# A change to a kernel

A Trainium2 kernel in Tile. Each change is traced through the code before it is run; then its result is given, and at the end why.

## The inputs

From the reference program:

~~~python
D_MODEL = 1024
BATCH = 1
SEQ = 512
DEPTH = 1
D_PLE = 256
M_HEADS = 4
M_QK = 128
M_V = 256
M_WIDTH = M_HEADS * M_V
M_CHUNK = 64
CONV_W = 4
A_HEADS = 8
A_DH = 64
A_WIDTH = A_HEADS * A_DH
IDX_HEADS = 8
IDX_DH = 64
TOPK_MAX = 256
Q_BLOCK = 128
REL_BUCKETS = 32
REL_MAX_DIST = 128
D_MIX = M_WIDTH + A_WIDTH
EPS = 1e-6
PROJ_SIZES = [
    M_HEADS * M_QK,
    M_HEADS * M_QK,
    M_WIDTH,
    M_WIDTH,
    M_WIDTH,
    2 * M_HEADS,
    A_WIDTH,
    A_WIDTH,
    A_WIDTH,
    A_WIDTH,
    IDX_HEADS * IDX_DH,
    IDX_DH,
    IDX_HEADS,
]
PROJ_TOTAL = int(sum(PROJ_SIZES))
SPLIT_POINTS = [int(v) for v in np.cumsum(PROJ_SIZES)[:-1]]
kernel_name = "hybrid_mlstm_dsa_parallel_heads"
_drawn_inputs = setup_inputs
def setup_inputs(seed: int = 0) -> dict:
    key = jax.random.key(seed)
    ks = jax.random.split(key, 16)
    f32 = jnp.float32
    x = jax.random.normal(ks[0], (BATCH, SEQ, D_MODEL), f32)
    p = jax.random.normal(ks[1], (DEPTH, BATCH, SEQ, D_PLE), f32)
    w_in = jax.random.normal(ks[2], (DEPTH, D_MODEL, PROJ_TOTAL), f32) * D_MODEL ** -0.5
    i_bias = 0.1 * jax.random.normal(ks[3], (DEPTH, M_HEADS), f32)
    f_bias = jnp.linspace(3.0, 6.0, M_HEADS, dtype=f32)[None] + 0.1 * jax.random.normal(ks[4], (DEPTH, M_HEADS), f32)
    b_gate = jnp.concatenate([i_bias, f_bias], axis=-1)
    conv_w = jax.random.normal(ks[5], (DEPTH, CONV_W, 2 * M_HEADS * M_QK), f32) * CONV_W ** -0.5
    w_out = jax.random.normal(ks[6], (DEPTH, D_MIX, D_MODEL), f32) * D_MIX ** -0.5
    norm_in = 1.0 + 0.1 * jax.random.normal(ks[7], (DEPTH, D_MODEL), f32)
    m_norm = 1.0 + 0.1 * jax.random.normal(ks[8], (DEPTH, M_WIDTH), f32)
    rel_bias = 0.5 * jax.random.normal(ks[9], (REL_BUCKETS, A_HEADS), f32)
    w_ple = jax.random.normal(ks[10], (DEPTH, D_PLE, D_MODEL), f32) * D_PLE ** -0.5
    w_ple_gate = jax.random.normal(ks[11], (DEPTH, D_MODEL, D_MODEL), f32) * D_MODEL ** -0.5
    norm_final = 1.0 + 0.1 * jax.random.normal(ks[12], (D_MODEL,), f32)
    return {"x": x, "p": p, "w_in": w_in, "b_gate": b_gate, "conv_w": conv_w, "w_out": w_out,
            "norm_in": norm_in, "m_norm": m_norm, "rel_bias": rel_bias, "w_ple": w_ple,
            "w_ple_gate": w_ple_gate, "norm_final": norm_final}
def setup_inputs(seed=0):
    import zlib
    import numpy as np
    out = dict(_drawn_inputs(seed))
    spreads = {}
    factors = {}
    for name, (base, spread) in spreads.items():
        noise = np.random.default_rng([zlib.crc32(name.encode()), seed]).standard_normal(out[name].shape)
        drawn = base * np.exp(spread * noise) if base else spread * noise
        out[name] = __import__('jax').numpy.asarray(drawn.astype(out[name].dtype))
    for name, factor in factors.items():
        out[name] = (out[name] * factor).astype(out[name].dtype)
    return out
~~~

## The kernel

This version passes the check below.

~~~python
import heapq
import math
from contextlib import ExitStack
from itertools import chain
import numpy as np
import concourse.bass as bass
import concourse.tile as tile
from concourse import mybir
from concourse.masks import make_identity
from concourse._compat import with_exitstack
F32 = mybir.dt.float32
F32R = mybir.dt.float32r
AF = mybir.ActivationFunctionType
OP = mybir.AluOpType
PSUM = bass.MemoryType.PSUM
DRAM = bass.MemoryType.DRAM
P = 128
S = 512
D = 1024
NT = S // P
KT = D // P
MH, MQK, MV = 4, 128, 256
AH, DH = 8, 64
IH, IDH = 8, 64
TOPK = min(256, S // 4)
BUCKETS, MAXDIST = 32, 128
DPLE = 256
EPS = 1e-6
NTMP, NHM, NKEEP = 7, 3, 37
COST_SC, COST_CV, COST_TK, COST_MX, RATE_M, RATE_A = 1.2, 1.6, 2.0, 2.0, 3.5, 3.9
SPLITP = range(40, 62, 2)
NR, NW, NS = 3, 4, 1
QK0 = 10
POOLW = (0, 1, 2)
SW = 1664
BIG = 1e30
C_MQ, C_MK, C_MV, C_MO, C_MZ = 0, 512, 1024, 2048, 3072
C_IF = 4096
C_AQ, C_AK, C_AV, C_AZ = 4104, 4616, 5128, 5640
C_IQ, C_IK, C_IW = 6152, 6664, 6728
@with_exitstack
def block_kernel(ctx: ExitStack, tc: tile.TileContext, x, p, w_in, b_gate, conv_w, w_out, norm_in,
                 m_norm, rel_bias, w_ple, w_ple_gate, norm_final, buckets, out):
    nc = tc.nc
    V, A, G, T = nc.vector, nc.scalar, nc.gpsimd, nc.tensor
    def pool(name, bufs=1, space=None):
        kw = {} if space is None else {"space": space}
        return ctx.enter_context(tc.tile_pool(name=name, bufs=bufs, **kw))
    cp = pool("const")
    wp = pool("weights")
    sp = pool("slots")
    dp = pool("scratch", space=DRAM)
    pp = pool("psum", space=PSUM)
    def urgent():
        return tc.high_priority(offset=4000)
    def slot(tag, bufs, dtype=F32, shape=(P, S), name=None):
        return sp.tile(list(shape), dtype, tag=tag, bufs=bufs, name=name or tag)
    def tmp(name, dtype=F32, shape=(P, S)):
        return slot("t", NTMP, dtype, shape, name)
    def keep(name, dtype=F32, shape=(P, S)):
        return slot("L", NKEEP, dtype, shape, name)
    def mm_bank(name):
        return pp.tile([P, S], F32, tag="mm", bufs=4, name=name)
    def x_bank(name, shape=(P, S)):
        return pp.tile(list(shape), F32, tag="x", bufs=4, name=name)
    def col(name, n=1, bufs=1):
        return cp.tile([P, n], F32, tag=name, bufs=bufs, name=name)
    def f(ap):
        return ap.bitcast(F32)
    xs = [[keep(f"x{i}_{c}") for c in range(2)] for i in range(NT)]
    with urgent():
        for i in range(NT):
            for c in range(2):
                nc.sync.dma_start(xs[i][c], x[0, i * P:(i + 1) * P, c * S:(c + 1) * S])
    vrows = cp.tile([48, P], F32, name="vrows")
    with urgent():
        nc.gpsimd.dma_start(vrows[0:8, :], norm_in[0].rearrange("(k p) -> k p", p=P))
        nc.gpsimd.dma_start(vrows[8:16, :], m_norm[0].rearrange("(k p) -> k p", p=P))
        nc.gpsimd.dma_start(vrows[16:48, :], conv_w[0].rearrange("j (k p) -> (j k) p", p=P))
    ident = cp.tile([P, P], F32, name="ident")
    make_identity(nc, ident)
    neghalf = col("neghalf", 16)
    G.memset(neghalf, -0.5)
    vcols = cp.tile([P, 56], F32, name="vcols")
    def g_in(kt):
        return vcols[:, kt:kt + 1]
    def g_m4(c):
        return vcols[:, 48 + c:49 + c]
    def cw(j, c):
        return vcols[:, 16 + 8 * j + c:17 + 8 * j + c]
    uH = sp.tile([P, KT, S], F32R, tag="uH", bufs=1, name="uH")
    uL = sp.tile([P, KT, S], F32R, tag="uL", bufs=1, name="uL")
    ss = cp.tile([P, NT, 4], F32, name="ss")
    KP = 2
    plan, loaded, ready, count = [], {}, {}, [0, 0, 0]
    def slab(src, k0, nk, cols):
        plan.append(([src[k0 * P:(k0 + nk) * P, c:c + m] for c, m in cols], nk))
    def load(k):
        srcs, nk = plan[k]
        n = sum(src.shape[1] for src in srcs)
        raw = wp.tile([P, KP * S], F32, tag="raw", bufs=NR, name="raw")[:, 0:nk * n].rearrange("p (k n) -> p k n", n=n)
        o = 0
        for src in srcs:
            m = src.shape[1]
            nc.sync.dma_start(raw[:, :, o:o + m], src.rearrange("(k p) c -> p k c", p=P))
            o += m
        loaded[k] = raw
    def split(k):
        raw = loaded.pop(k)
        nk, n = raw.shape[1:]
        h = wp.tile([P, KP * S], F32R, tag="wh", bufs=NW, name="wh")[:, 0:nk * n].rearrange("p (k n) -> p k n", n=n)
        l = wp.tile([P, KP * S], F32R, tag="wl", bufs=NW, name="wl")[:, 0:nk * n].rearrange("p (k n) -> p k n", n=n)
        ready[k] = h, l
        halves = [slice(0, nk // 2), slice(nk // 2, nk)]
        jobs.extend((k, A.activation, (h[:, q, :], raw[:, q, :], AF.Copy)) for q in halves)
        E = G if k in SPLITP else V
        jobs.extend((k, E.tensor_tensor, (l[:, q, :], raw[:, q, :], f(h)[:, q, :], OP.subtract)) for q in halves)
    jobs = []
    def work():
        k, fn, args = jobs.pop(0)
        fn(*args)
        if (not jobs or jobs[0][0] != k) and count[0] < len(plan):
            load(count[0])
            count[0] += 1
    def feed(k):
        while count[1] < min(k + NS + 1, len(plan)):
            split(count[1])
            count[1] += 1
        while jobs and jobs[0][0] <= k:
            work()
    def piece():
        k = count[2]
        feed(k)
        count[2] += 1
        return ready.pop(k)
    back, credit, clock, due, pace = [], [0.0], [0], [], [1.0]
    def later(n, fn, *args):
        heapq.heappush(due, (clock[0] + n, len(order), fn, args))
        order.append(None)
    order = []
    def tick():
        clock[0] += 1
        if jobs:
            work()
        while due and due[0][0] <= clock[0]:
            _, _, fn, args = heapq.heappop(due)
            fn(*args)
        credit[0] += pace[0]
        while back and credit[0] >= 0.0:
            g = back[0]
            cost = next(g, None)
            if cost is None:
                back.remove(g)
            else:
                credit[0] -= cost
        if not back:
            credit[0] = 0.0
    def pair(b):
        return [(C_AK + P * b, P), (C_AQ + P * b, P)]
    for cols in ([(C_IQ, S)], [(C_MQ, S)], [(C_MK, S)], [(C_MV, S)], [(C_MV + S, S)], [(C_MO, S)], [(C_MZ, S)],
                 [(C_MO + S, S)], [(C_MZ + S, S)], pair(0), [(C_AV, S)], pair(1), pair(2), pair(3), [(C_AZ, S)]):
        nk = KP * S // sum(m for _, m in cols)
        for k0 in range(0, KT, nk):
            slab(w_in[0], k0, nk, cols)
    for half in (range(0, 8, KP), range(8, 12, KP)):
        for c in range(2):
            for k0 in half:
                slab(w_out[0], k0, KP, [(c * S, S)])
    for c in range(2):
        slab(w_ple[0], 0, 2, [(c * S, S)])
        for k0 in range(0, KT, KP):
            slab(w_ple_gate[0], k0, KP, [(c * S, S)])
    def dense_fm(nb, evac, tok0=0, name="fm"):
        nt = S - tok0
        banks = [mm_bank(f"{name}{b}") for b in range(nb)]
        k0 = 0
        while k0 < KT:
            h, l = piece()
            nk = h.shape[1]
            for b in range(nb):
                bs = slice(b * P, (b + 1) * P)
                for k in range(nk):
                    kt = k0 + k
                    T.matmul(banks[b][:, 0:nt], h[:, k, bs], uH[:, kt, tok0:], start=(kt == 0), stop=False)
                    T.matmul(banks[b][:, 0:nt], h[:, k, bs], uL[:, kt, tok0:], start=False, stop=False)
                    T.matmul(banks[b][:, 0:nt], l[:, k, bs], uH[:, kt, tok0:], start=False, stop=(kt == KT - 1))
                    if kt == KT - 1:
                        evac(b, banks[b])
                    tick()
                    yield
            k0 += nk
    def dense_tm(aH, aL, kts, evac, name="tm", late=False):
        banks = [mm_bank(f"{name}{i}") for i in range(NT)]
        for k0 in range(0, len(kts), KP):
            sub = kts[k0:k0 + KP]
            h, l = piece()
            steps = [(i, k) for i in range(NT) for k in range(KP)]
            if late and k0 + KP >= len(kts):
                steps.sort(key=lambda t: t[1])
            for i, k in steps:
                kt = sub[k]
                first = k0 + k == 0
                last = k0 + k == len(kts) - 1
                T.matmul(banks[i], aH(kt, i), h[:, k, :], start=first, stop=False)
                T.matmul(banks[i], aH(kt, i), l[:, k, :], start=False, stop=False)
                T.matmul(banks[i], aL(kt, i), h[:, k, :], start=False, stop=last)
                if last:
                    evac(i, banks[i])
                tick()
                yield
    def run(*gens):
        for g in gens:
            for _ in g:
                pass
    def weave(main, fill, rate):
        due = 0.0
        for k, _ in enumerate(main):
            due += rate(k)
            while due >= 1.0:
                due -= 1.0
                next(fill, None)
        run(fill)
    def u_h(kt, i):
        return uH[:, kt, i * P:(i + 1) * P]
    def u_l(kt, i):
        return uL[:, kt, i * P:(i + 1) * P]
    gb = cp.tile([P, 2], F32, name="gb")
    G.memset(gb[:, 0:1], 0.0)
    G.memset(gb[:, 1:2], 1.0)
    G.memset(gb[64:72, 1:2], float(IH) ** -0.5)
    NM = 108
    wv = w_in[0].rearrange("(k p) c -> p k c", p=P)
    qi, iqp, iqw, xt = {}, {}, {}, {}
    def evac_iq(b, ps):
        n = S - P
        half = [slice(0, 64), slice(64, 128)]
        for s in range(2):
            t = qi[2 * b + s] = keep(f"qi{2 * b + s}", F32R, (P, n))
            A.activation(t[half[s], :], ps[half[s], 0:n], AF.Copy, scale=IDH ** -0.5)
        for s in range(2):
            t = qi[2 * b + s]
            V.scalar_tensor_tensor(t[half[1 - s], :], ps[half[s], 0:n], IDH ** -0.5, f(t[half[s], :]),
                                   op0=OP.mult, op1=OP.subtract)
    def iq_step(b, kt):
        h, l = iqw[kt // KP]
        k, bs, n = kt % KP, slice(b * P, (b + 1) * P), S - P
        if b not in iqp:
            iqp[b] = mm_bank(f"iq{b}")
        T.matmul(iqp[b][:, 0:n], h[:, k, bs], uH[:, kt, P:], start=(kt == 0), stop=False)
        T.matmul(iqp[b][:, 0:n], l[:, k, bs], uH[:, kt, P:], start=False, stop=False)
        T.matmul(iqp[b][:, 0:n], h[:, k, bs], uL[:, kt, P:], start=False, stop=(kt == KT - 1))
    def misc_step(kt):
        T.matmul(mps[0:NM, :], mh[:, kt, :], uH[:, kt, :], start=(kt == 0), stop=False)
        T.matmul(mps[0:NM, :], ml[:, kt, :], uH[:, kt, :], start=False, stop=False)
        T.matmul(mps[0:NM, :], mh[:, kt, :], uL[:, kt, :], start=False, stop=(kt == KT - 1))
    def turn(kt, i):
        T.transpose(xt[kt][:, i * P:(i + 1) * P], xs[i][kt // 4][:, (kt % 4) * P:(kt % 4 + 1) * P], ident)
    def spread(i):
        T.transpose(rps[:, i * P:(i + 1) * P], ss[:, i, 3:4].to_broadcast([P, P]), ident)
    def weights(kt):
        q, k = kt // KP, kt % KP
        if k == 0:
            iqw[q] = [wp.tile([P, KP, S], F32R, tag=t, bufs=NW, name=t) for t in ("wh", "wl")]
        h, l = iqw[q]
        A.activation(h[:, k, :], loaded[q][:, k, :], AF.Copy)
        (G if kt in POOLW else V).tensor_tensor(l[:, k, :], loaded[q][:, k, :], f(h)[:, k, :], OP.subtract)
    us = {}
    def scaled(kt):
        us[kt] = tmp("u")
        V.scalar_tensor_tensor(us[kt], xt[kt], g_in(kt), rB, op0=OP.mult, op1=OP.mult)
    def high(kt):
        A.activation(uH[:, kt, :], us[kt], AF.Copy)
    def low(kt):
        V.tensor_tensor(uL[:, kt, :], us.pop(kt), f(uH[:, kt, :]), OP.subtract)
    load(0)
    load(1)
    EN = mybir.EngineType
    with tc.manual_schedule(engines={EN.PE, EN.DVE, EN.Activation, EN.Pool}):
        for kt in range(4):
            xt[kt] = mm_bank(f"xt{kt}")
        vps = x_bank("vps")
        xt[4], xt[5] = x_bank("xt4"), x_bank("xt5")
        rps = x_bank("rps")
        for i in range(NT):
            if i == 3:
                T.transpose(vps[:, 0:48], vrows, ident[0:48, 0:48])
                V.tensor_copy(vcols[:, 0:48], vps[:, 0:48])
                V.tensor_scalar(vcols[:, 48:56], vcols[:, 8:16], 0.25, None, op0=OP.mult)
            for kt in range(4):
                turn(kt, i)
            for c in range(2):
                junk = tmp("junk")
                A.activation(junk, xs[i][c], AF.Square, scale=D ** -0.5, accum_out=ss[:, i, c:c + 1])
            V.scalar_tensor_tensor(ss[:, i, 2:3], ss[:, i, 0:1], EPS, ss[:, i, 1:2], op0=OP.add, op1=OP.add)
            G.tensor_tensor(ss[:, i, 3:4], ss[:, i, 2:3], neghalf[:, 0:1], OP.pow)
        for i in range(3):
            spread(i)
        weights(0)
        turn(4, 0)
        turn(4, 1)
        turn(4, 2)
        spread(3)
        turn(4, 3)
        for i in range(NT):
            turn(5, i)
        rB = tmp("rB")
        A.activation(rB, rps, AF.Copy)
        xt[6] = x_bank("xt6")
        for i in range(NT):
            turn(6, i)
        for kt in range(KT):
            if kt == 0:
                scaled(0)
                scaled(1)
            high(kt)
            low(kt)
            if kt < KT - 1:
                weights(kt + 1)
            if kt < KT - 2:
                scaled(kt + 2)
            if kt == 0:
                mraw = wp.tile([P, KT, 80], F32, tag="raw", bufs=NR, name="mraw")
                nc.sync.dma_start(mraw[:, :, 0:72], wv[:, :, C_IK:C_IK + 72])
                nc.sync.dma_start(mraw[:, :, 72:80], wv[:, :, C_IF:C_IF + 8])
                nc.sync.dma_start(gb[72:76, 0:1], b_gate[0, 0:4].rearrange("(h o) -> h o", o=1))
                nc.sync.dma_start(gb[104:108, 0:1], b_gate[0, 4:8].rearrange("(h o) -> h o", o=1))
                load(2)
                load(3)
            if kt == 3:
                mh = wp.tile([P, KT, NM], F32R, tag="wh", bufs=NW, name="mh")
                ml = wp.tile([P, KT, NM], F32R, tag="wl", bufs=NW, name="ml")
                G.memset(f(mh)[:, :, 76:104], 0.0)
                G.memset(f(ml)[:, :, 76:104], 0.0)
                for a, b, n in ((0, 0, 76), (104, 76, 4)):
                    A.activation(mh[:, :, a:a + n], mraw[:, :, b:b + n], AF.Copy)
                    G.tensor_tensor(ml[:, :, a:a + n], mraw[:, :, b:b + n], f(mh)[:, :, a:a + n], OP.subtract)
            if kt == 7:
                feed(5)
            for b in range(min(kt + 1, 4)):
                for k in range(kt if b < kt or kt >= 4 else 0, kt + 1):
                    iq_step(b, k)
            if kt == 2:
                xt[7] = x_bank("xt7")
                for i in range(NT):
                    turn(7, i)
            if kt == 5:
                mps = x_bank("mps")
                for k in range(6):
                    misc_step(k)
            if kt == 6:
                for q in range(4):
                    loaded.pop(q)
                for q in range(4, 4 + NR):
                    load(q)
                count[:] = [4 + NR, 4, 4]
        misc_step(6)
        misc_step(7)
    ctx.enter_context(tc.manual_schedule(engines={EN.PE, EN.DVE, EN.Activation, EN.Pool}))
    for b in range(4):
        evac_iq(b, iqp[b])
    k1 = keep("ik1", F32R)
    k2 = keep("ik2", F32R)
    rw = [keep(f"rows{r}") for r in range(4)]
    for o in (0, 64):
        A.activation(k1[o:o + 64, :], mps[0:64, :], AF.Copy)
    A.activation(rw[0][64:76, :], mps[64:76, :], AF.Identity, bias=gb[64:76, 0:1], scale=gb[64:76, 1:2])
    A.activation(rw[0][96:108, :], mps[96:108, :], AF.Identity, bias=gb[96:108, 0:1])
    for o in (0, 64):
        V.tensor_tensor(k2[o:o + 64, :], mps[0:64, :], f(k1[0:64, :]), OP.subtract)
    iwt = cp.tile([P, NT, 12], F32, name="iwt")
    rb = cp.tile([BUCKETS, AH], F32, name="rb")
    nc.sync.dma_start(rb, rel_bias)
    oh = tmp("oh", shape=(BUCKETS, S))
    nc.sync.dma_start(oh, buckets)
    tv = sp.tile([P, SW], F32, tag="sH", bufs=1, name="tv")[0:AH, 0:S]
    V.memset(tv[:, 256:S], BIG)
    tdram = dp.tile([AH, P, S], F32, name="tdram")
    def prepare():
        yield 10.0
        iw_ps = x_bank("iw_ps")
        for i in range(1, NT):
            T.transpose(iw_ps[:, i * 12:(i + 1) * 12], rw[0][64:76, i * P:(i + 1) * P], ident[64:76, 64:76])
        yield 1.0
        V.tensor_copy(iwt[:, 1:, :], iw_ps[:, 12:48].rearrange("p (i c) -> p i c", c=12))
        tv_ps = x_bank("tv_ps")
        T.matmul(tv_ps[0:AH, :], rb, oh, start=True, stop=True)
        yield 2.0
        V.tensor_copy(tv[:, 0:256], tv_ps[0:AH, 0:256])
        yield 2.0
        nc.scalar.dma_start(tdram[:, :, 0:384],
                            tv[:, 0:384].rearrange("h (o c) -> h o c", o=1).to_broadcast([AH, P, 384]))
    def load_bias():
        t = sp.tile([P, AH, 2 * P], F32, tag="tz", bufs=1, name="tz")
        nc.scalar.dma_start(t, bass.AP(tensor=tdram.tensor, offset=tdram.offset + P - 1,
                                     ap=[[S - 1, P], [P * S, AH], [1, 2 * P]]))
        return t
    mqk = {}
    def conv(c, raw):
        y = mqk[c]
        for j in range(1, 4):
            V.scalar_tensor_tensor(y[:, j:], raw[:, 0:S - j], cw(3 - j, c), y[:, j:], op0=OP.mult, op1=OP.add)
            yield COST_CV
        A.activation(raw, y, AF.Tanh, scale=0.5)
        yield COST_CV
        V.scalar_tensor_tensor(y, raw, 1.0, y, op0=OP.add, op1=OP.mult)
        yield 1.0
    def evac_qk(c0):
        def go(b, ps):
            c = c0 + b
            y = mqk[c] = keep(f"mqk{c}")
            raw = keep(f"raw{c}")
            A.activation(raw, ps, AF.Copy)
            A.activation(y, ps, AF.Copy, scale=cw(3, c))
            back.insert(len(back) - 1, conv(c, raw))
        return go
    fr = [r[96:108, :] for r in rw]
    lr = [r[64:76, :] for r in rw]
    ones = col("ones")
    G.memset(ones, 1.0)
    OFF = [0, 512, 896, 1152]
    adram = dp.tile([MH, 1280], F32, name="adram")
    def sequences():
        A.activation(fr[1], fr[0], AF.Abs)
        A.activation(fr[2], fr[1], AF.Exp, scale=-1.0)
        yield 3.0
        A.activation(fr[1], fr[2], AF.Ln, bias=1.0)
        yield 3.0
        V.scalar_tensor_tensor(lr[2], fr[0], 0.0, fr[1], op0=OP.min, op1=OP.subtract)
        yield 1.0
        V.tensor_tensor_scan(lr[1], lr[2], lr[0], 0.0, op0=OP.add, op1=OP.max)
        yield 2.0
        arow = sp.tile([P, SW], F32, tag="sL", bufs=1, name="arow")
        ar = arow[64:76]
        for j in range(NT):
            n = S - j * P
            seg = ar[:, OFF[j]:OFF[j] + n]
            V.tensor_tensor_scan(seg, ones[64:76, :].to_broadcast([12, n]), lr[2][:, j * P:], 0.0, op0=OP.mult, op1=OP.add)
            yield 1.0
            V.tensor_tensor(lr[3][:, j * P:(j + 1) * P], lr[0][:, j * P:(j + 1) * P], seg[:, 0:P], OP.subtract)
            V.tensor_tensor(seg, seg, lr[1][:, j * P:], OP.subtract)
            yield 1.0
        later(2, nc.scalar.dma_start, adram, arow[72:76, 0:1280])
    sel, ended = {}, [False]
    def scores():
        def summed(sc, r, i, h):
            w = iwt[:, i, h:h + 1]
            if h == 0:
                V.tensor_scalar(sc, r, w, None, op0=OP.mult)
            else:
                V.scalar_tensor_tensor(sc, r, w, sc, op0=OP.mult, op1=OP.add)
        def causal(sc, i):
            G.affine_select(out=sc[:, i * P:], in_=sc[:, i * P:], compare_op=OP.is_ge, fill=-1e38, base=0,
                            pattern=[[-1, P]], channel_multiplier=1)
        for i in range(1, NT):
            n = (i + 1) * P
            sc = sel[i] = keep(f"sc{i}", shape=(P, n))
            for h in range(IH):
                ps = x_bank("is_ps", (P, n))
                lhs = qi[h][:, (i - 1) * P:i * P]
                T.matmul(ps, lhs, k1[:, 0:n], start=True, stop=False)
                T.matmul(ps, lhs, k2[:, 0:n], start=False, stop=True)
                r = tmp("relu", shape=(P, n))
                later(1, A.activation, r, ps, AF.Relu)
                later(2, summed, sc, r, i, h)
                yield COST_SC
            later(4, causal, sc, i)
    def topk():
        for r in range(TOPK // 8):
            for i in range(1, NT):
                m8 = col(f"m8_{i}", 8, bufs=2)
                V.max(out=m8, in_=sel[i])
                yield COST_TK / 2
                V.match_replace(out=sel[i], in_to_replace=m8, in_values=sel[i], imm_value=-3e38)
                yield COST_TK / 2
        for i in range(1, NT):
            V.tensor_scalar(sel[i], sel[i], -2e38, BIG, op0=OP.is_gt, op1=OP.mult)
            yield 1.0
        ended[0] = True
    back += [prepare(), scores(), sequences(), topk()]
    run(dense_fm(4, evac_qk(0), name="mq"), dense_fm(4, evac_qk(4), name="mk"))
    vH, vL = {}, {}
    def evac_mv(c):
        def go(i, ps):
            for d, dd in ((0, vH), (1, vL)):
                dd[i, c] = keep(f"v{d}_{i}_{c}", F32R, (P, 2, MV + 2))
            src = ps.rearrange("p (h v) -> p h v", h=2)
            G.memset(f(vH[i, c])[:, :, MV:], 1.0)
            G.memset(f(vL[i, c])[:, :, MV:], 0.0)
            A.activation(vH[i, c][:, :, 0:MV], src, AF.Copy)
            later(1, V.tensor_tensor, vL[i, c][:, :, 0:MV], src, f(vH[i, c])[:, :, 0:MV], OP.subtract)
        return go
    for c in range(2):
        run(dense_tm(u_h, u_l, list(range(KT)), evac_mv(c), name="mv"))
    gcol = cp.tile([P, 2, NT, MH], F32, name="gcol")
    def gate_columns():
        gc_ps = x_bank("gc_ps")
        for q, r in ((0, 3), (1, 1)):
            for i in range(NT):
                o = (q * NT + i) * 12
                T.transpose(gc_ps[:, o:o + 12], lr[r][:, i * P:(i + 1) * P], ident[64:76, 64:76])
            yield 1.0
        yield 1.0
        gc = gc_ps[:, 0:96].rearrange("p (q i c) -> p q i c", q=2, c=12)
        V.tensor_copy(gcol[:, 0], gc[:, 0, :, 8:12])
        V.tensor_scalar(gcol[:, 1], gc[:, 1, :, 8:12], -43.0, None, op0=OP.max)
        yield 2.0
        A.activation(gcol[:, 1], gcol[:, 1], AF.Exp, scale=-2.0)
        yield 2.0
        V.tensor_scalar(gcol[:, 1], gcol[:, 1], EPS, None, op0=OP.mult)
    back.insert(0, gate_columns())
    go = {}
    def evac_o(b0):
        def ev(b, ps):
            go[b0 + b] = keep(f"go{b0 + b}")
            A.activation(go[b0 + b], ps, AF.Tanh, scale=0.5)
        return ev
    def evac_z(b0):
        def ev(b, ps):
            sz = tmp("sz")
            g = go[b0 + b]
            A.activation(sz, ps, AF.Tanh, scale=0.5)
            later(1, V.scalar_tensor_tensor, sz, sz, 1.0, ps, OP.add, OP.mult)
            later(2, V.scalar_tensor_tensor, g, g, 1.0, sz, OP.add, OP.mult)
        return ev
    def gates_oz(c):
        yield from dense_fm(4, evac_o(4 * c), name="o")
        yield from dense_fm(4, evac_z(4 * c), name="z")
    mixH, mixL = {}, {}
    def split_mix(h):
        for c in (2 * h, 2 * h + 1):
            mixH[c], mixL[c] = keep(f"mixH{c}", F32R), keep(f"mixL{c}", F32R)
            A.activation(mixH[c], go[c], AF.Copy)
            yield COST_MX
            V.tensor_tensor(mixL[c], go[c], f(mixH[c]), OP.subtract)
            yield COST_MX
    qkH, qkL = {}, {}
    def split_qk(h):
        for c in (h, 4 + h):
            y = mqk.pop(c)
            qkH[c], qkL[c] = keep(f"qkH{c}", F32R), keep(f"qkL{c}", F32R)
            A.activation(qkH[c], y, AF.Copy)
            later(2, V.tensor_tensor, qkL[c], y, f(qkH[c]), OP.subtract)
    ex, sHL = {}, {}
    def decays_load(h, j):
        n = S - j * P
        e = ex[h, j] = tmp("e", shape=(P, n))
        nc.scalar.dma_start(e, bass.AP(tensor=adram.tensor, offset=adram.offset + h * 1280 + OFF[j],
                                       ap=[[0, P], [1, n]]))
    def decays(h, j):
        e = ex[h, j]
        G.affine_select(out=e[:, 0:P], in_=e[:, 0:P], compare_op=OP.is_ge, fill=-BIG, base=0,
                        pattern=[[1, P]], channel_multiplier=-1)
        later(2, A.activation, e, e, AF.Exp, gcol[:, 0, j, h:h + 1])
    def state_scores(h, j):
        if j == 0:
            sHL[h] = [sp.tile([P, SW], F32R, tag=t, bufs=1, name=t) for t in ("sH", "sL")]
        sH, sL = sHL[h]
        n = S - j * P
        seg = slice(OFF[j], OFF[j] + n)
        e = ex.pop((h, j))
        ps = x_bank("st_ps", (P, n))
        js, ts = slice(j * P, (j + 1) * P), slice(j * P, S)
        T.matmul(ps, qkH[4 + h][:, js], qkH[h][:, ts], start=True, stop=False)
        T.matmul(ps, qkH[4 + h][:, js], qkL[h][:, ts], start=False, stop=False)
        T.matmul(ps, qkL[4 + h][:, js], qkH[h][:, ts], start=False, stop=True)
        later(1, V.scalar_tensor_tensor, e, ps, 0.25 * MQK ** -0.5, e, OP.mult, OP.mult)
        later(2, A.activation, sH[:, seg], e, AF.Copy)
        later(3, V.tensor_tensor, sL[:, seg], e, f(sH[:, seg]), OP.subtract)
    def numerators(h, i):
        sH, sL = sHL[h]
        c = h // 2
        ps = x_bank("nm_ps", (P, MV + 2))
        for j in range(i + 1):
            o = OFF[j] + (i - j) * P
            aH, aL = sH[:, o:o + P], sL[:, o:o + P]
            bH, bL = vH[j, c][:, h % 2, :], vL[j, c][:, h % 2, :]
            T.matmul(ps, aH, bH, start=(j == 0), stop=False)
            T.matmul(ps, aH, bL, start=False, stop=False)
            T.matmul(ps, aL, bH, start=False, stop=(j == i))
        st = col("st", 4, bufs=4)
        hm = sp.tile([P, MV], F32, tag="hm", bufs=NHM, name="hm")
        def squares():
            A.activation(st[:, 0:1], ps[:, MV:MV + 1], AF.Square, scale=EPS ** 0.5)
            A.activation(hm, ps[:, 0:MV], AF.Square, scale=MV ** -0.5, accum_out=st[:, 1:2])
        def factor():
            V.scalar_tensor_tensor(st[:, 2:3], st[:, 0:1], gcol[:, 1, i, h:h + 1], st[:, 1:2], op0=OP.max, op1=OP.add)
            G.tensor_tensor(st[:, 3:4], st[:, 2:3], neghalf[:, 0:1], OP.pow)
        def turned():
            hp = x_bank("hp_ps", (P, MV))
            for q in range(2):
                T.transpose(hp[:, q * P:(q + 1) * P], hm[:, q * P:(q + 1) * P], ident)
            later(1, gate, hp)
        def gate(hp):
            for q in range(2):
                g = go[2 * h + q][:, i * P:(i + 1) * P]
                V.scalar_tensor_tensor(g, hp[:, q * P:(q + 1) * P], g_m4(2 * h + q), g, op0=OP.mult, op1=OP.mult)
            if i == NT - 1:
                back.insert(0, split_mix(h))
        later(1, squares)
        later(2, factor)
        later(4, A.activation, hm, ps[:, 0:MV], AF.Copy, 0.0, st[:, 3:4])
        later(8, turned)
    def mlstm():
        steps = [(fn, h, k) for h in range(MH) for fn in (state_scores, numerators) for k in range(NT)]
        for k, (fn, h, i) in enumerate(steps):
            fn(h, i)
            for ahead, prep in ((1, decays), (2, decays_load)):
                if k + ahead < len(steps) and steps[k + ahead][0] is state_scores:
                    later(1, prep, *steps[k + ahead][1:])
            if fn is numerators and i == 0 and h < MH - 1:
                later(2, split_qk, h + 1)
            yield
    az = {}
    def evac_az(b, ps):
        az[b] = keep(f"az{b}")
        A.activation(az[b], ps, AF.Tanh, scale=0.5)
        later(1, V.scalar_tensor_tensor, az[b], az[b], 1.0, ps, OP.add, OP.mult)
    av = {}
    def evac_av(i, ps):
        t = av[i] = sp.tile([P, AH, 2 * DH], F32R, tag="av", bufs=NT, name=f"av{i}")
        src = ps.rearrange("p (h d) -> p h d", h=AH)
        A.activation(t[:, :, 0:DH], src, AF.Copy)
        later(1, V.tensor_tensor, t[:, :, DH:], src, f(t)[:, :, 0:DH], OP.subtract)
    aq, ak1, ak2 = {}, {}, {}
    def evac_aqk(pair):
        def go(b, ps):
            half = [slice(0, 64), slice(64, 128)]
            for s in range(2):
                h, me, other = 2 * pair + s, half[s], half[1 - s]
                if b == 1:
                    t = aq[h] = keep(f"aq{h}", F32R)
                    later(s, A.activation, t[me, :], ps[me, :], AF.Copy, 0.0, -DH ** -0.5)
                    later(s + 2, V.scalar_tensor_tensor, t[other, :], ps[me, :], -DH ** -0.5, f(t[me, :]),
                          OP.mult, OP.subtract)
                else:
                    t1, t2 = ak1[h], ak2[h] = keep(f"ak1_{h}", F32R), keep(f"ak2_{h}", F32R)
                    for q, o in enumerate((me, other)):
                        later(s + q, A.activation, t1[o, :], ps[me, :], AF.Copy)
                        later(2 * s + q + 3, V.tensor_tensor, t2[o, :], ps[me, :], f(t1[me, :]), OP.subtract)
        return go
    def attention():
        units = [(h, i) for h in range(AH) for i in range(NT)]
        prob, pt, ha = {}, {}, {}
        def masks(h, i):
            n = (i + 1) * P
            t = prob[h, i] = tmp("pr", shape=(P, n))
            if i > 1:
                G.tensor_scalar(t[:, 0:n - 256], sel[i][:, 0:n - 256], tz[:, h, 0:1], None, op0=OP.add)
            if i > 0:
                G.tensor_tensor(t[:, n - 256:], sel[i][:, n - 256:], tz[:, h, :], OP.add)
        def logits(h, i):
            n = (i + 1) * P
            ps = x_bank("lg_ps", (P, n))
            lhs = aq[h][:, i * P:n]
            T.matmul(ps, lhs, ak1[h][:, 0:n], start=True, stop=False)
            T.matmul(ps, lhs, ak2[h][:, 0:n], start=False, stop=True)
            sm = col("sm", 4, bufs=6)
            t = prob[h, i]
            def least():
                V.tensor_tensor_reduce(t, ps, tz[:, h, P:] if i == 0 else t, 1.0, 3e38, OP.add, OP.min, sm[:, 0:1])
            def norm():
                V.reciprocal(sm[:, 2:3], sm[:, 1:2])
                if i % 2 == 0:
                    V.tensor_scalar(t, t, sm[:, 2:3], None, op0=OP.mult)
            later(1, least)
            later(2, lambda: A.activation(t, t, AF.Exp, bias=sm[:, 0:1], scale=-1.0, accum_out=sm[:, 1:2]))
            later(3, norm)
            if i % 2:
                later(4, A.activation, t, t, AF.Copy, 0.0, sm[:, 2:3])
        def turned(t, i):
            return bass.AP(tensor=t.tensor, offset=t.offset + P * i, ap=[list(t.ap[0]), [3 * P, i + 1], [1, P]])
        def flip(h, tiles):
            if tiles[0] == 0:
                pt[h] = [sp.tile([P, SW], F32R, tag=n, bufs=1, name=n) for n in ("sH", "sL")]
            tH, tL = pt[h]
            ps = x_bank("pt_ps", (P, sum(tiles) + len(tiles), P))
            o = 0
            for i in tiles:
                pr = prob.pop((h, i))
                for j in range(i + 1):
                    T.transpose(ps[:, o + j, :], pr[:, j * P:(j + 1) * P], ident)
                part = ps[:, o:o + i + 1, :]
                later(1, A.activation, turned(tH, i), part, AF.Copy)
                later(2, V.tensor_tensor, turned(tL, i), part, f(turned(tH, i)), OP.subtract)
                o += i + 1
        def values(h):
            tH, tL = pt.pop(h)
            op = x_bank("av_ps")
            for j in range(NT):
                w, js = av[j][:, h, :], slice(4 * P * j, 4 * P * j + S - j * P)
                T.matmul(op[:, j * P:], w, tH[:, js], start=(j == 0), stop=False)
                T.matmul(op[:, j * P:], w, tL[:, js], start=False, stop=(j == NT - 1))
            b, s = h // 2, h % 2
            if s == 0:
                ha[b] = keep(f"ha{b}")
            lo = tmp("lo", shape=(DH, S))
            later(1, A.activation, lo, op[DH:, :], AF.Copy)
            later(2, V.tensor_tensor, ha[b][s * DH:(s + 1) * DH, :], op[0:DH, :], lo, OP.add)
        def close(b):
            c = 8 + b
            mixH[c] = keep(f"mixH{c}", F32R)
            mixL[c] = keep(f"mixL{c}", F32R)
            V.scalar_tensor_tensor(az[b], ha.pop(b), 0.5, az[b], op0=OP.mult, op1=OP.mult)
            later(1, A.activation, mixH[c], az[b], AF.Copy)
            later(2, V.tensor_tensor, mixL[c], az[b], f(mixH[c]), OP.subtract)
        n = len(units)
        turns_at, values_at = {}, {}
        for k, (h, i) in enumerate(units):
            turns_at.setdefault(k + (4 if i == 0 else 3), (h, []))[1].append(i)
        for h in range(AH):
            values_at[NT * h + 8] = h
        masks(*units[0])
        for k in range(NT * AH + 5):
            if k < n:
                logits(*units[k])
            if k + 1 < n:
                later(1, masks, *units[k + 1])
            if k in values_at:
                h = values_at[k]
                values(h)
                if h % 2:
                    later(4 if h > 3 else 40 if h == 1 else 14, close, h // 2)
            if k in turns_at:
                flip(*turns_at[k])
            yield
    def attention_in(b):
        return dense_fm(2, evac_aqk(b), name="aqk")
    hs = {}
    def load_residual(c):
        for i in range(NT):
            hs[i, c] = keep(f"h{i}_{c}")
            nc.sync.dma_start(hs[i, c], x[0, i * P:(i + 1) * P, c * S:(c + 1) * S])
    def evac_out(c, half):
        def ev(i, ps):
            V.tensor_tensor(hs[i, c], ps, hs[i, c], OP.add)
            if half and c:
                later(3, turn_h, c, i, mm_bank("hT_ps").rearrange("p (k t) -> p k t", t=P))
        return ev
    def project(c, half):
        yield from dense_tm(lambda kt, i: mixH[kt][:, i * P:(i + 1) * P], lambda kt, i: mixL[kt][:, i * P:(i + 1) * P],
                            list(range(8, 12) if half else range(8)), evac_out(c, half), name="wo", late=half and c == 0)
    tz = load_bias()
    for k, _ in enumerate(gates_oz(0)):
        if k == 32:
            pace[0] = 0.6
        if k == QK0:
            split_qk(0)
        if k == QK0 + 12:
            decays_load(0, 0)
            decays_load(0, 1)
        if k == QK0 + 18:
            decays(0, 0)
    pace[0] = 0.8
    weave(mlstm(), chain(gates_oz(1), attention_in(0), dense_tm(u_h, u_l, list(range(KT)), evac_av, name="av")),
          lambda k: RATE_M)
    while not ended[0]:
        tick()
    pace[0] = 1.0
    later(96, load_residual, 0)
    later(124, load_residual, 1)
    weave(attention(), chain(attention_in(1), attention_in(2), attention_in(3), dense_fm(4, evac_az, name="az"),
                             project(0, 0), project(1, 0)), lambda k: RATE_A)
    plt = sp.tile([P, SW], F32, tag="sH", bufs=1, name="plt")
    pl = plt[:, 0:NT * DPLE].rearrange("p (i c) -> p i c", c=DPLE)
    nc.sync.dma_start(pl, p[0, 0].rearrange("(i p) c -> p i c", p=P))
    run(project(0, 1))
    hH = sp.tile([P, KT, S], F32R, tag="uH", bufs=1, name="hH")
    hL = sp.tile([P, KT, S], F32R, tag="uL", bufs=1, name="hL")
    pH, pL = {}, {}
    def turn_h(c, i, ps):
        for k in range(4):
            T.transpose(ps[:, k, :], hs[i, c][:, k * P:(k + 1) * P], ident)
        dst = (slice(None), slice(4 * c, 4 * c + 4), slice(i * P, (i + 1) * P))
        later(1, A.activation, hH[dst], ps, AF.Copy)
        later(2, V.tensor_tensor, hL[dst], ps, f(hH[dst]), OP.subtract)
    def turns():
        for i in range(NT):
            turn_h(0, i, x_bank("hT_ps", (P, 4, P)))
            yield 2.0
        for k in range(2):
            ps = x_bank(f"ppt{k}")
            for i in range(NT):
                T.transpose(ps[:, i * P:(i + 1) * P], pl[:, i, k * P:(k + 1) * P], ident)
            pH[k], pL[k] = keep(f"pH{k}", F32R), keep(f"pL{k}", F32R)
            later(1, A.activation, pH[k], ps, AF.Copy)
            later(2, V.tensor_tensor, pL[k], ps, f(pH[k]), OP.subtract)
            yield 2.0
    ple = {}
    def ple_product(c):
        h, l = piece()
        for i in range(NT):
            ps = ple[i, c] = x_bank(f"ple{i}_{c}")
            for k in range(2):
                ts = slice(i * P, (i + 1) * P)
                T.matmul(ps, pH[k][:, ts], h[:, k, :], start=(k == 0), stop=False)
                T.matmul(ps, pH[k][:, ts], l[:, k, :], start=False, stop=False)
                T.matmul(ps, pL[k][:, ts], h[:, k, :], start=False, stop=(k == 1))
                tick()
    back.append(turns())
    run(project(1, 1))
    gf = sp.tile([P, SW], F32, tag="sL", bufs=1, name="gf")
    nc.sync.dma_start(gf[:, 0:D], bass.AP(tensor=norm_final.tensor, offset=norm_final.offset, ap=[[0, P], [1, D]]))
    gfin = [gf[:, c * S:(c + 1) * S] for c in range(2)]
    fs = [col(f"fs{i}", 4) for i in range(NT)]
    def soft(i, c, ps, o, n):
        sg = tmp("sgg", shape=(P, n))
        A.activation(sg, ps[:, o:o + n], AF.Tanh, scale=0.5)
        return sg
    def add(sg, i, c, o, n):
        t = hs[i, c][:, o:o + n]
        V.scalar_tensor_tensor(sg, sg, 1.0, ple[i, c][:, o:o + n], op0=OP.add, op1=OP.mult)
        V.scalar_tensor_tensor(t, sg, 0.5, t, op0=OP.mult, op1=OP.add)
    def square(sg, i, c, o, n, acc):
        A.activation(sg, hs[i, c][:, o:o + n], AF.Square, scale=D ** -0.5, accum_out=acc)
    def evac_gate0(i, ps):
        sg = soft(i, 0, ps, 0, S)
        later(1, add, sg, i, 0, 0, S)
        later(3, square, sg, i, 0, 0, S, fs[i][:, 0:1])
        later(5, V.tensor_tensor, hs[i, 0], hs[i, 0], gfin[0], OP.mult)
    def factor(i):
        r = fs[i][:, 3:4]
        V.tensor_scalar(r, fs[i][:, 0:1], fs[i][:, 1:2], EPS, op0=OP.add, op1=OP.add)
        G.tensor_tensor(r, r, neghalf[:, 0:1], OP.pow)
    def store(i):
        r = fs[i][:, 3:4]
        A.activation(hs[i, 0], hs[i, 0], AF.Copy, scale=r)
        V.scalar_tensor_tensor(hs[i, 1], hs[i, 1], r, gfin[1], op0=OP.mult, op1=OP.mult)
        nc.sync.dma_start(out[0, i * P:(i + 1) * P, S:], hs[i, 1])
        later(1, nc.scalar.dma_start, out[0, i * P:(i + 1) * P, 0:S], hs[i, 0])
    def evac_gate1(i, ps, at=(1, 3, 4, 6)):
        sg = soft(i, 1, ps, 0, S)
        later(at[0], add, sg, i, 1, 0, S)
        later(at[1], square, sg, i, 1, 0, S, fs[i][:, 1:2])
        later(at[2], factor, i)
        later(at[3], store, i)
    def evac_last(i, parts):
        r, w = fs[i][:, 3:4], S // 2
        for q, ps in enumerate(parts):
            o = q * w
            sg = soft(i, 1, ps, o, w)
            if q == 0:
                later(1, add, sg, i, 1, o, w)
                later(2, square, sg, i, 1, o, w, fs[i][:, 1:2])
                later(3, V.tensor_scalar, r, fs[i][:, 1:2], fs[i][:, 0:1], EPS, OP.add, OP.add)
                yield
            else:
                add(sg, i, 1, o, w)
                t = hs[i, 1][:, o:]
                V.tensor_tensor_reduce(sg, t, t, 1.0 / D, 0.0, OP.mult, OP.add, fs[i][:, 2:3])
                V.tensor_tensor(r, r, fs[i][:, 2:3], OP.add)
        G.tensor_tensor(r, r, neghalf[:, 0:1], OP.pow)
        V.scalar_tensor_tensor(hs[i, 1], hs[i, 1], r, gfin[1], op0=OP.mult, op1=OP.mult)
        A.activation(hs[i, 0], hs[i, 0], AF.Copy, scale=r)
        nc.sync.dma_start(out[0, i * P:(i + 1) * P, S:], hs[i, 1])
        nc.scalar.dma_start(out[0, i * P:(i + 1) * P, 0:S], hs[i, 0])
        yield
    def h_h(kt, i):
        return hH[:, kt, i * P:(i + 1) * P]
    def h_l(kt, i):
        return hL[:, kt, i * P:(i + 1) * P]
    ple_product(0)
    run(dense_tm(h_h, h_l, list(range(KT)), evac_gate0, name="wg"))
    ple_product(1)
    wg = []
    def gate_step(i, ps, cs, kt):
        if kt // KP == len(wg):
            wg.append(piece())
        h, l = wg[kt // KP]
        T.matmul(ps[:, cs], h_h(kt, i), h[:, kt % KP, cs], start=(kt == 0), stop=False)
        T.matmul(ps[:, cs], h_h(kt, i), l[:, kt % KP, cs], start=False, stop=False)
        T.matmul(ps[:, cs], h_l(kt, i), h[:, kt % KP, cs], start=False, stop=(kt == KT - 1))
        tick()
    two = [mm_bank(f"wg{i}") for i in range(2)]
    for k0 in range(0, KT, KP):
        for i in range(2):
            for k in range(KP):
                gate_step(i, two[i], slice(0, S), k0 + k)
            if k0 + KP == KT:
                evac_gate1(i, two[i])
    ps = mm_bank("wg2")
    for kt in range(KT):
        gate_step(2, ps, slice(0, S), kt)
    evac_gate1(2, ps, (2, 5, 7, 13))
    parts = [mm_bank(f"wg3_{q}") for q in range(2)]
    done = evac_last(3, parts)
    for q, ps in enumerate(parts):
        for kt in range(KT):
            gate_step(3, ps, slice(q * S // 2, (q + 1) * S // 2), kt)
        if q:
            while due:
                _, _, fn, args = heapq.heappop(due)
                fn(*args)
        next(done)
def _bucket_table():
    t = np.zeros((BUCKETS, S), np.float32)
    exact = BUCKETS // 2
    for c in range(256):
        d = 255 - c
        b = d
        if d >= exact:
            v = np.log(np.float32(d) / np.float32(exact)) / np.float32(math.log(MAXDIST / exact))
            b = min(exact + int(np.float32(v) * np.float32(BUCKETS - exact)), BUCKETS - 1)
        t[b, c] = -1.0
    return t
_INS = ["x", "p", "w_in", "b_gate", "conv_w", "w_out", "norm_in", "m_norm", "rel_bias", "w_ple",
        "w_ple_gate", "norm_final"]
def kernel(**inputs):
    import concourse.bacc as _bacc
    from concourse.bass_utils import run_bass_kernel_spmd as _run
    nc = _bacc.Bacc("TRN2", target_bir_lowering=False, num_devices=1)
    arrays, args = {}, []
    named = [(n, np.ascontiguousarray(inputs[n])) for n in _INS] + [("buckets", _bucket_table())]
    for name, a in named:
        arrays[f"in_{name}_dram"] = a
        args.append(nc.dram_tensor(f"in_{name}_dram", a.shape, mybir.dt.from_np(a.dtype), kind="ExternalInput").ap())
    args.append(nc.dram_tensor("out_0_dram", (1, S, D), F32, kind="ExternalOutput").ap())
    with tile.TileContext(nc) as tc:
        block_kernel(tc, *args)
    r = _run(nc, [arrays], core_ids=[0])
    return r.results[0]["out_0_dram"]
~~~

## The check

Each version is built for the chip and then run in the instruction-level simulator with its race detector on. The run must end, and the outputs must be finite and agree with the reference within bounds. A version can fail by a data race, a semaphore race, a deadlock, NaN or inf, wrong values, a read of memory that it has not written, or a refusal by the build. The simulator fills memory that was never written with NaN and refuses most reads of bytes that still belong to an earlier tile. Tile gives a tile its slot at its first write; tiles of one tag take their slots in the order in which the code first writes them, while other ready work may be reordered; a deadlock over slots is found when the kernel is built.

## Change 1, to the kernel above

~~~diff
--- before.py
+++ after.py
@@ -102,7 +102,9 @@
         o = 0
         for src in srcs:
             m = src.shape[1]
-            nc.sync.dma_start(raw[:, :, o:o + m], src.rearrange("(k p) c -> p k c", p=P))
+            src = src.rearrange("(k p) c -> p k c", p=P)
+            for q in ([slice(0, 1), slice(1, nk)] if k == 0 else [slice(0, nk)]):
+                nc.sync.dma_start(raw[:, q, o:o + m], src[:, q, :])
             o += m
         loaded[k] = raw
     def split(k):
@@ -247,8 +249,8 @@
         if b not in iqp:
             iqp[b] = mm_bank(f"iq{b}")
         T.matmul(iqp[b][:, 0:n], h[:, k, bs], uH[:, kt, P:], start=(kt == 0), stop=False)
-        T.matmul(iqp[b][:, 0:n], l[:, k, bs], uH[:, kt, P:], start=False, stop=False)
-        T.matmul(iqp[b][:, 0:n], h[:, k, bs], uL[:, kt, P:], start=False, stop=(kt == KT - 1))
+        T.matmul(iqp[b][:, 0:n], h[:, k, bs], uL[:, kt, P:], start=False, stop=False)
+        T.matmul(iqp[b][:, 0:n], l[:, k, bs], uH[:, kt, P:], start=False, stop=(kt == KT - 1))
     def misc_step(kt):
         T.matmul(mps[0:NM, :], mh[:, kt, :], uH[:, kt, :], start=(kt == 0), stop=False)
         T.matmul(mps[0:NM, :], ml[:, kt, :], uH[:, kt, :], start=False, stop=False)
@@ -265,9 +267,10 @@
         A.activation(h[:, k, :], loaded[q][:, k, :], AF.Copy)
         (G if kt in POOLW else V).tensor_tensor(l[:, k, :], loaded[q][:, k, :], f(h)[:, k, :], OP.subtract)
     us = {}
-    def scaled(kt):
-        us[kt] = tmp("u")
-        V.scalar_tensor_tensor(us[kt], xt[kt], g_in(kt), rB, op0=OP.mult, op1=OP.mult)
+    def scaled(kt, ts=slice(0, S)):
+        if kt not in us:
+            us[kt] = tmp("u")
+        V.scalar_tensor_tensor(us[kt][:, ts], xt[kt][:, ts], g_in(kt), rB[:, ts], op0=OP.mult, op1=OP.mult)
     def high(kt):
         A.activation(uH[:, kt, :], us[kt], AF.Copy)
     def low(kt):
@@ -279,40 +282,46 @@
         for kt in range(4):
             xt[kt] = mm_bank(f"xt{kt}")
         vps = x_bank("vps")
+        rps = x_bank("rps")
         xt[4], xt[5] = x_bank("xt4"), x_bank("xt5")
-        rps = x_bank("rps")
         for i in range(NT):
             if i == 3:
                 T.transpose(vps[:, 0:48], vrows, ident[0:48, 0:48])
                 V.tensor_copy(vcols[:, 0:48], vps[:, 0:48])
-                V.tensor_scalar(vcols[:, 48:56], vcols[:, 8:16], 0.25, None, op0=OP.mult)
             for kt in range(4):
                 turn(kt, i)
-            for c in range(2):
-                junk = tmp("junk")
-                A.activation(junk, xs[i][c], AF.Square, scale=D ** -0.5, accum_out=ss[:, i, c:c + 1])
-            V.scalar_tensor_tensor(ss[:, i, 2:3], ss[:, i, 0:1], EPS, ss[:, i, 1:2], op0=OP.add, op1=OP.add)
+            junk = [tmp(f"junk{c}") for c in range(2)]
+            A.activation(junk[0], xs[i][0], AF.Square, scale=D ** -0.5, accum_out=ss[:, i, 0:1])
+            V.tensor_tensor_reduce(junk[1], xs[i][1], xs[i][1], 1.0 / D, EPS, OP.mult, OP.add, ss[:, i, 1:2])
+            V.tensor_tensor(ss[:, i, 2:3], ss[:, i, 0:1], ss[:, i, 1:2], OP.add)
             G.tensor_tensor(ss[:, i, 3:4], ss[:, i, 2:3], neghalf[:, 0:1], OP.pow)
         for i in range(3):
             spread(i)
-        weights(0)
-        turn(4, 0)
-        turn(4, 1)
-        turn(4, 2)
+        most, rest = slice(0, 3 * P), slice(3 * P, S)
+        rB = tmp("rB")
+        A.activation(rB[:, most], rps[:, most], AF.Copy)
+        scaled(0, most)
+        for i in range(3):
+            turn(4, i)
         spread(3)
         turn(4, 3)
+        V.tensor_copy(rB[:, rest], rps[:, rest])
+        scaled(0, rest)
+        A.activation(uH[:, 0, most], us[0][:, most], AF.Copy)
+        weights(0)
+        V.tensor_copy(uH[:, 0, rest], us[0][:, rest])
         for i in range(NT):
             turn(5, i)
-        rB = tmp("rB")
-        A.activation(rB, rps, AF.Copy)
+        iqp[1] = x_bank("iq1")
         xt[6] = x_bank("xt6")
         for i in range(NT):
             turn(6, i)
         for kt in range(KT):
             if kt == 0:
-                scaled(0)
                 scaled(1)
-            high(kt)
+                V.tensor_scalar(vcols[:, 48:56], vcols[:, 8:16], 0.25, None, op0=OP.mult)
+            else:
+                high(kt)
             low(kt)
             if kt < KT - 1:
                 weights(kt + 1)
@@ -336,11 +345,11 @@
                     G.tensor_tensor(ml[:, :, a:a + n], mraw[:, :, b:b + n], f(mh)[:, :, a:a + n], OP.subtract)
             if kt == 7:
                 feed(5)
-            for b in range(min(kt + 1, 4)):
-                for k in range(kt if b < kt or kt >= 4 else 0, kt + 1):
+            for b in range(min(kt + 2, 4)):
+                for k in range(kt if b < kt + 1 or kt >= 3 else 0, kt + 1):
                     iq_step(b, k)
-            if kt == 2:
-                xt[7] = x_bank("xt7")
+            if kt == 3:
+                xt[7] = mm_bank("xt7")
                 for i in range(NT):
                     turn(7, i)
             if kt == 5:
~~~

### Trace

1. The hunks, in order.
 - `load`: each source is rearranged first. For `k == 0` the DMA is split into slab rows `0:1` and `1:nk` of `raw`.
 - `iq_step`: the `uL` matmul moves ahead of the `l` matmul, and `stop` moves with the last one.
 - `scaled`: gains a token slice `ts` and creates `us[kt]` only once.
 - Prologue: `rps` is requested before `xt4`. One Square moves to V as `tensor_tensor_reduce` with EPS as its seed. `rB`, `us[0]` and `uH[:,0]` are built in slices 0:384 and 384:512. `weights(0)` comes later, and `vcols[:,48:56]` moves to kt 0.
 - Banks: `iqp[1]` comes from tag `x`, and `xt[7]` from tag `mm` at kt 3. The b/k ranges of the loop change.

2. `load(0)`: `plan[0]` has cols `[(C_IQ, S)]`, so nk = 2*512//512 = 2. The slices are 0:1 and 1:2, disjoint and covering. `m` is taken before `src` is rebound, and `n` was summed from the original shapes. The destination is `raw[:, q, 0:512]` with partitions in dim 0 and a contiguous last dim. For other k, `slice(0, nk)` gives the old transfer. Both writes go to one tile, and Tile tracks them for the reader in `weights`.

3. Does the reduce produce the same statistic? `evac_last` has the same argument order: `(sg, t, t, 1.0 / D, 0.0, OP.mult, OP.add, fs...)`, while `least` passes 3e38 as the seed for min. So the fifth argument is the initial value. Column 1 becomes EPS + sum(x²)/D and column 0 is sum(x²)/D over the other half. `V.tensor_tensor(ss[:, i, 2:3], ...add)` adds them, so EPS is counted once. Inputs are SBUF at partition 0; the output `junk[1]` is a full F32 tile.

4. Tag `t` has 7 slots. There are 8 junk tiles, as before, first written A, V, A, V in code order. The eighth needs only the first one's own write finished. Then come `rB`, `us[0]`, `us[1]` and `us[2]`; each needs an earlier junk tile, all of whose accessors are behind it in the code. At most three `u` tiles plus `rB` live together.

5. Slices of `rB` and `us[0]`. `A.activation(rB[:, most], rps[:, most])` follows spread 0, 1, 2, which write columns 0:384. `scaled(0, most)` reads `xt[0]`, `g_in(0)` and `rB[:, most]`; `vcols[:, 0:48]` was copied at i == 3. `spread(3)` then writes 384:512, V copies them, and `scaled(0, rest)` finds key 0 in `us` and fills the same tile. The key goes only at `low(0)`'s `us.pop`. Every byte is written before `low(0)` reads the whole tile.

6. `spread(3)` writes the bank that A is reading. Could PE collide? The Trainium skill's page "PSUM — Partial Sum Buffer" makes such an overlap an error. Here both accesses go to tile `rps`, and Tile orders same-bank pairs of different engines inside a tensor, so PE waits for A and V waits for PE.

7. `uH[:, 0]`: A writes 0:384, V writes 384:512, and the loop skips `high(0)`. Does V's F32R output carry the rounded value? Previously high parts came only from A. V already writes F32R tiles (`uL`, `wl`), so the output type is accepted, and V works in fp32 and converts to the output type. `low(0)` subtracts the stored `f(uH)`, so the split is consistent with whatever was stored. If V stored unrounded bits, the low part would be 0 and kt 0 of tokens 384:512 would lose precision; the printed code does not settle this fully, but a converting write is the plain reading.

8. `weights(0)` still precedes the first `iq_step`, and `scaled(1)` still precedes `high(1)`. `vcols[:, 48:56]` is read by `g_m4` only in `gate`, long after kt 0.

9. Tag `x`, 4 banks, by first write: vps, rps, xt4, xt5. `turn(6)` writes xt6 next and needs one bank: vps, read only by the `vcols` copy earlier. `iq1` was requested before xt6 but is first written in kt 0, so it takes rps, whose readers (A and V copies) are all earlier. `mps` at kt 5 needs one of xt4, xt5, xt6: `scaled(4)` was emitted at kt 2. No bank waits on something later in the code.

10. Tag `mm`, 4 banks: xt0..xt3. iq0 at kt 0 needs xt0, last read by `scaled(0, rest)`. iq2 at kt 1 needs a second bank: xt1, read by `scaled(1)` at kt 0. iq3 at kt 2 needs xt2, read by `scaled(2)` at the kt 0 trip. xt7 at kt 3 needs xt3, read by `scaled(3)` at kt 1. `scaled(7)` is emitted at kt 5, after the turns. After that `mq0..3` need iq0, iq2, iq3 and xt7, all read by then (`evac_iq`, `scaled(7)`).

11. Loop coverage for accumulation.
 - kt 0: b 0 takes k 0 (0 < 1); b 1 takes range(0,1).
 - kt 1: b 0, 1 take k 1; b 2 takes k 0, 1.
 - kt 2: b 0, 1, 2 take k 2; b 3 takes 0, 1, 2.
 - kt 3 to 7: all four take k = kt.
 Each b gets 0..7 once, starting at `start=(kt == 0)` and ending with the `l` matmul at kt 7 carrying `stop`. The first matmul of each group, with h and uH, is unchanged, so bits are cleared once per bank. The xt7 transposes go to their own bank and clear nothing of a group.

12. Tag `wh`/`wl`, 4 slots: iqw0, iqw1, iqw2, mh, then iqw3 at kt 5. Its slot is iqw0, last read at kt 2 (b 3, k 0 and 1). `raw` order is 0, 1, mraw, 2, 3 as before. `load(2)` waits for `weights(0)` and `weights(1)`, both ahead of it in the code. `load(3)` waits for `weights(3)`, emitted at kt 2, which itself needs only raw 1, so no cycle forms.

13. `evac_iq(1, iqp[1])` reads a `(P, S)` bank from `x`, the same shape. A and V reads of it are ordered inside the tile. `iw_ps` comes later in the code and can take any freed `x` bank.

14. Weighing: no race, cycle, unwritten read or illegal operand was found. The riskiest new access is the split `uH[:, 0]` with V writing an F32R high part; `low`'s subtraction of `f(uH[:, kt, :])` closes it if the write converts. The riskiest bank move is iq1 in rps's bank, closed by both `rB` copies preceding it. The forecast is a pass, with a small remainder for rounding on V that flips top-k picks.

Verdict before the run: it passes the check (chance of passing: 90 in 100).

### Result

The version passed the check.

## Why change 1 passed

A near version deadlocked:

~~~text
DeadlockException: Deadlock detected!
Tile iq0_188 (needed by I-189, InstMatmult from kernel.py::251) is waiting for a slot of tag 'mm' of pool 'psum' (bufs=4); all of that tag's slots are held by xt0_110, xt1_111, xt2_112, xt3_113.
Tile raw_186 (needed by I-187, InstDMACopy from kernel.py::107) is waiting for a slot of tag 'raw' (without tag= or offset=, a tile's tag is its name) of pool 'weights' (bufs=3); all of that tag's slots are held by mraw_179, raw_106, raw_184.
If the tiles on a line above must be live at the same time, raise bufs= for their tag or give some of them another tag.
  line 955, in kernel: with tile.TileContext(nc) as tc:
~~~

From that version to this one (the hunks that bear on the fault; 4 others are left out):

~~~diff
--- before.py
+++ after.py
@@ -293,68 +285,47 @@
         rps = x_bank("rps")
         xt[4], xt[5] = x_bank("xt4"), x_bank("xt5")
-        rB = tmp("rB")
-        for i in range(1, NT):
+        for i in range(NT):
             if i == 3:
                 T.transpose(vps[:, 0:48], vrows, ident[0:48, 0:48])
                 V.tensor_copy(vcols[:, 0:48], vps[:, 0:48])
-            for kt in range(6):
+            for kt in range(4):
                 turn(kt, i)
-            rows(i)
-            if i == 2:
-                spread(1)
-        spread(2)
-        A.activation(rB[:, MOST], rps[:, MOST], AF.Copy)
-        scaled(0, MOST)
+            junk = [tmp(f"junk{c}") for c in range(2)]
+            A.activation(junk[0], xs[i][0], AF.Square, scale=D ** -0.5, accum_out=ss[:, i, 0:1])
+            V.tensor_tensor_reduce(junk[1], xs[i][1], xs[i][1], 1.0 / D, EPS, OP.mult, OP.add, ss[:, i, 1:2])
+            V.tensor_tensor(ss[:, i, 2:3], ss[:, i, 0:1], ss[:, i, 1:2], OP.add)
+            G.tensor_tensor(ss[:, i, 3:4], ss[:, i, 2:3], neghalf[:, 0:1], OP.pow)
+        for i in range(3):
+            spread(i)
+        most, rest = slice(0, 3 * P), slice(3 * P, S)
+        rB = tmp("rB")
+        A.activation(rB[:, most], rps[:, most], AF.Copy)
+        scaled(0, most)
+        for i in range(3):
+            turn(4, i)
+        spread(3)
+        turn(4, 3)
+        V.tensor_copy(rB[:, rest], rps[:, rest])
+        scaled(0, rest)
+        A.activation(uH[:, 0, most], us[0][:, most], AF.Copy)
         weights(0)
+        V.tensor_copy(uH[:, 0, rest], us[0][:, rest])
+        for i in range(NT):
+            turn(5, i)
         iqp[1] = x_bank("iq1")
-        spread(3)
-        A.activation(rB[:, LAST], rps[:, LAST], AF.Copy)
-        high(0, MOST)
-        scaled(0, LAST)
-        high(0, LAST)
-        LATE = slice(P, S)
+        xt[6] = x_bank("xt6")
+        for i in range(NT):
+            turn(6, i)
         for kt in range(KT):
             if kt == 0:
-                scaled(1, LATE)
-                low(0, LATE)
-                weights(1)
-                scaled(2, LATE)
-            elif kt < 3:
-                high(kt, LATE)
-                low(kt, LATE)
-                weights(kt + 1)
-                if kt == 1:
-                    V.tensor_scalar(vcols[:, 48:56], vcols[:, 8:16], 0.25, None, op0=OP.mult)
-                    rows(0)
-                    for k in range(6):
-                        turn(k, 0)
-                    spread(0)
-                    A.activation(rB[:, FIRST], rps[:, FIRST], AF.Copy)
-                    for k in range(2):
-                        scaled(k, FIRST)
-                    for k in range(2):
-                        high(k, FIRST)
-                    xt[6] = x_bank("xt6")
-                    for i in range(NT):
-                        turn(6, i)
-                    scaled(3)
-                else:
-                    scaled(2, FIRST)
-                    high(2, FIRST)
-                    scaled(4)
-                    for k in range(2):
-                        low(k, FIRST)
-                        us.pop(k)
+                scaled(1)
+                V.tensor_scalar(vcols[:, 48:56], vcols[:, 8:16], 0.25, None, op0=OP.mult)
             else:
                 high(kt)
-                low(kt)
-                if kt == 3:
-                    low(2, FIRST)
-                    us.pop(2)
-                us.pop(kt)
-                if kt < KT - 1:
-                    weights(kt + 1)
-                if kt < KT - 2:
-                    scaled(kt + 2)
+            low(kt)
+            if kt < KT - 1:
+                weights(kt + 1)
+            if kt < KT - 2:
+                scaled(kt + 2)
             if kt == 0:
                 mraw = wp.tile([P, KT, 80], F32, tag="raw", bufs=NR, name="mraw")
~~~

The tightest place is the four banks of tag `mm`, all first held by `xt[0]` to `xt[3]`. `iq_step(0, 0)` at kt 0 makes the first write of `iq0`, so one of them must be released by instructions that do not stand behind it on PE. Here `for i in range(NT)` does all four turns of `xt[0]` first, and `scaled(0, most)` and `scaled(0, rest)` read it before the kt loop.

The near version left token block 0 out: `for i in range(1, NT)`. Its `turn(k, 0)` and `scaled(k, FIRST)` came inside kt 1, behind kt 0's `iq_step`. PE runs under `manual_schedule`, so the matmul waited for xt0 while xt0's remaining transpose stood behind that matmul. The message says this: `iq0_188` waits on `mm`, held by `xt0_110` to `xt3_113`.

The `raw_186` line is likely a consequence: as the third load traced after `raw_106` (`mraw`, `load(2)`, `load(3)`), it needs slab 1's slot, whose readers in `weights(2)` and `weights(3)` come after the stuck point.

The rule is that a slot is freed only after all accessors of its tile; it comes from the message and Tile's slot handling.

The trace in hindsight. Step 10 decided it: it names xt0's last reader, `scaled(0, rest)`, as earlier than iq0's first write. Steps 9 and 12 do the same for `x` and `wh`/`wl`, and step 12 finds no cycle for `raw`. Recounted, xt1, xt2 and xt3 are last read by `scaled(1)` and `scaled(2)` at kt 0 and `scaled(3)` at kt 1, before iq2, iq3 and xt7; each b in step 11 gets k 0 to 7 once. Step 7 rested on a guess about V's conversion to F32R; the pass settles only that the simulator's values stay within bounds, and the stored bits on a chip are not run.

To carry over. When part of a tile's writes or reads moves later under a manual schedule, check for each tag with full slots that the old tile's last accessor still precedes the next tile's first write or, as for `load(3)` here, that no cycle forms, above all when both are on one in-order engine.
